# A change to a kernel

A Trainium2 kernel in Tile for eight cores. Each change is traced through the code before it is run; then its result is given, and at the end why.

## The inputs

From the reference program:

~~~python
D_MODEL = 1024
BATCH = 1
SEQ = 256
DEPTH = 2
N_Q_HEADS = 16
N_KV_HEADS = 2
HEAD_DIM = 64
WINDOW = 128
ATT_BLOCK = 128
GLA_HEADS = 4
GLA_DK = 128
GLA_DV = 256
GLA_RANK = 16
GLA_GATE_NORMALIZER = 16.0
GLA_CHUNK = 16
D_FF = 2816
N_MOD = 9
EPS = 1e-6
ATT_Q_W = N_Q_HEADS * HEAD_DIM
ATT_KV_W = N_KV_HEADS * HEAD_DIM
GLA_K_W = GLA_HEADS * GLA_DK
GLA_V_W = GLA_HEADS * GLA_DV
IN_SPLIT_SIZES = (ATT_Q_W, ATT_KV_W, ATT_KV_W, GLA_K_W, GLA_K_W, GLA_V_W, GLA_RANK, GLA_V_W, D_MODEL, D_MODEL)
IN_COLS = ATT_Q_W + 2 * ATT_KV_W + 2 * GLA_K_W + 2 * GLA_V_W + GLA_RANK + 2 * D_MODEL
kernel_name = 'hybrid_swa_gla_macaron_adaln'
_drawn_inputs = setup_float32
def setup_float32(seed: int = 0) -> dict:
    key = jax.random.key(0)
    ks = jax.random.split(key, 20)
    def w(k, shape, fan_in, gain=1.0):
        return jax.random.normal(k, shape, jnp.float32) * (gain * fan_in ** -0.5)
    def norm_gain(k, shape):
        return 1.0 + 0.02 * jax.random.normal(k, shape, jnp.float32)
    L = DEPTH
    return {
        'x': jax.random.normal(ks[0], (BATCH, SEQ, D_MODEL), jnp.float32),
        'c': jax.random.normal(ks[1], (BATCH, D_MODEL), jnp.float32),
        'ada_w': w(ks[2], (L, D_MODEL, N_MOD * D_MODEL), D_MODEL, 0.5),
        'ada_b': 0.02 * jax.random.normal(ks[3], (L, N_MOD * D_MODEL), jnp.float32),
        'norm1': norm_gain(ks[4], (L, D_MODEL)),
        'ffn1_w_in': w(ks[5], (L, D_MODEL, 2 * D_FF), D_MODEL),
        'ffn1_w_out': w(ks[6], (L, D_FF, D_MODEL), D_FF),
        'norm_mix': norm_gain(ks[7], (L, D_MODEL)),
        'mix_w_in': w(ks[8], (L, D_MODEL, IN_COLS), D_MODEL),
        'attn_sinks': jax.random.normal(ks[9], (L, N_Q_HEADS), jnp.float32),
        'gla_w_gate': w(ks[10], (L, GLA_RANK, GLA_K_W), GLA_RANK),
        'gla_b_gate': 0.1 * jax.random.normal(ks[11], (L, GLA_K_W), jnp.float32),
        'gla_out_norm': norm_gain(ks[12], (L, GLA_DV)),
        'mix_w_out': w(ks[13], (L, D_MODEL, D_MODEL), D_MODEL),
        'norm2': norm_gain(ks[14], (L, D_MODEL)),
        'ffn2_w_in': w(ks[15], (L, D_MODEL, 2 * D_FF), D_MODEL),
        'ffn2_w_out': w(ks[16], (L, D_FF, D_MODEL), D_FF),
        'final_norm': norm_gain(ks[17], (D_MODEL,)),
    }
def setup_float32(seed=0):
    import zlib
    import numpy as np
    out = dict(_drawn_inputs(seed))
    spreads = {}
    factors = {'norm1': 8.0,
     'norm_mix': 8.0,
     'attn_sinks': 64.0,
     'gla_b_gate': 7.801,
     'gla_out_norm': 8.0,
     'norm2': 8.0,
     'final_norm': 8.115}
    for name, (base, spread) in spreads.items():
        noise = np.random.default_rng([zlib.crc32(name.encode()), seed]).standard_normal(out[name].shape)
        drawn = base * np.exp(spread * noise) if base else spread * noise
        out[name] = __import__('jax').numpy.asarray(drawn.astype(out[name].dtype))
    for name, factor in factors.items():
        out[name] = (out[name] * factor).astype(out[name].dtype)
    return out
def setup_inputs():
    return {k: jnp.asarray(v).astype(jnp.bfloat16) for k, v in setup_float32(0).items()}
~~~

## The kernel

This version passes the check below. Parts that the changes do not touch are left out, as marked.

~~~python
import numpy as np
import concourse.bass as bass
from concourse import mybir
ALL = ("core_a", "core_b", "hbm")
G8 = [list(range(8))]
F32 = mybir.dt.float32
F16 = mybir.dt.float16
BF = mybir.dt.bfloat16
I32 = mybir.dt.int32
ACT = mybir.ActivationFunctionType
ALU = mybir.AluOpType
AX = mybir.AxisListType
EPS = 1e-6
D = 1024
FS = 352
W = 144
US = 16.0
def input_shard_spec():
    pair = ("core_a", "core_b")
    return {
        "x": (None, None, ALL),
        "norm1": (None, ALL),
        "norm_mix": (None, ALL),
        "norm2": (None, ALL),
        "final_norm": (ALL,),
        "ffn1_w_out": (None, ALL, None),
        "ffn2_w_out": (None, ALL, None),
        "attn_sinks": (None, ALL),
        "gla_w_gate": (None, None, pair),
        "gla_b_gate": (None, pair),
        "gla_out_norm": (None, "hbm"),
    }
def kernel(tc, ins, outs):
    nc = tc.nc
    from contextlib import ExitStack
    with ExitStack() as es:
        cst = es.enter_context(tc.sbuf_pool(name="cst", bufs=1))
        wpool = es.enter_context(tc.sbuf_pool(name="wts", bufs=1))
        rbuf = es.enter_context(tc.sbuf_pool(name="rbuf", bufs=1))
        wk = es.enter_context(tc.sbuf_pool(name="wk", bufs=2))
        xp = es.enter_context(tc.sbuf_pool(name="xp", bufs=1))
        pp = es.enter_context(tc.psum_pool(name="pp", bufs=1))
        v, a, pe, g, sp = nc.vector, nc.scalar, nc.tensor, nc.gpsimd, nc.sync
        shared = []
        def rb(shape, dt, name):
            t = rbuf.tile(shape, dt, name=name)
            shared.append(t[:])
            return t
        R = {}
# ... lines 50 to 52 left out
        def ssbuf(key, quad0):
            if quad0:
                t, q = sst[nslot[0]], 0
                nslot[0] += 1
            else:
                t, q = sst[nslot[1] // 3], 1 + nslot[1] % 3
                nslot[1] += 1
            R[key] = t[32 * q:32 * q + 8, :]
            P0[key] = 32 * q
# ... lines 62 to 77 left out
        sem_of = {k: cc.sems[i] for i, k in enumerate(R)}
        def gather(key, src, out=None, pat="R p f -> S p R f", a2a=False):
            out = (R[key] if key[0] in ("ss", "sg") else R[key][:]) if out is None else out
            kw = {"rearrange" if a2a else "repeat": pat}
            inc = cc.remote_dma_broadcast_einops(out, src, remote_sem=sem_of[key], **kw)
            cc.wait_inc(sem_of[key], inc, acquire=[out])
        EV = {}
        now = [0.0]
        pe_free = [0.0]
        banks = [pp.tile([128, 512], F32, name=f"bank{i}") for i in range(8)]
        free = list(banks)
        class St:
            def __init__(self, gen, clock, parent=None):
                self.gen, self.clock, self.parent = gen, clock, parent
                self.kids, self.block, self.send = 0, None, None
        streams = []
        def spawn(gen, clock=0.0, parent=None):
            streams.append(St(gen, clock, parent))
        def ready(st):
            if st.kids:
                return None
            if st.block is None:
                return st.clock
            kind, arg = st.block
            if kind == "until":
                t = EV.get(arg)
                return None if t is None else max(st.clock, t)
            return st.clock if len(free) >= arg else None
        def run():
            while streams:
                best = None
                for st in streams:
                    t = ready(st)
                    if t is not None and (best is None or t < best[0]):
                        best = (t, st)
                assert best is not None, [(s.block, s.clock) for s in streams]
                t, st = best
                st.clock = t
                val = None
                if st.block is not None and st.block[0] == "bank":
                    val = [free.pop(0) for _ in range(st.block[1])]
                st.block = None
                now[0] = t
                try:
                    y = st.gen.send(val)
                except StopIteration:
                    streams.remove(st)
                    if st.parent is not None:
                        st.parent.kids -= 1
                        st.parent.clock = max(st.parent.clock, st.clock)
                    continue
                if isinstance(y, list):
                    st.kids = len(y)
                    for gq in y:
                        spawn(gq, st.clock, st)
                elif isinstance(y, tuple) and y[0] == "pe":
                    pe_free[0] = max(st.clock, pe_free[0]) + y[1]
                    st.clock = pe_free[0]
                elif isinstance(y, tuple):
                    st.block = y
                else:
                    st.clock += y
        def done(key, d=0.0):
            EV[key] = now[0] + d
        pid_s = sp.partition_id()
        pid_a = a.partition_id()
        pid_v = v.partition_id()
        paced = []
        WINDOW = 3
        def load(out, in_):
            i = sp.dma_start(out=out, in_=in_)
            if len(paced) >= WINDOW:
                tc.add_manual_dep(
                    i.ins,
                    paced[-WINDOW].ins.name,
                    mybir.DependencyInfo(mybir.DependencyClass.Sync, mybir.DependencyReason.DATA),
                    reason="pace",
                )
            paced.append(i)
        vrow1 = cst.tile([12, 128], BF, name="vrow1")
        xrow = cst.tile([128, 2, 128], BF, name="xrow")
        a.dma_start(out=xrow[:], in_=ins["x"][0].rearrange("(t p) f -> p t f", p=128))
        a.dma_start(out=vrow1[0:8, :], in_=ins["c"][0].rearrange("(k p) -> k p", p=128))
        a.dma_start(out=vrow1[8:10, :], in_=ins["norm1"][:, :])
        a.dma_start(out=vrow1[10:12, :], in_=ins["ada_b"][0].rearrange("(j n) -> j n", n=1024)[0:2, bass.ds(pid_a * 128, 128)])
        ada01_t = wpool.tile([128, 2304], BF, name="ada", bufs=4)
        ada01 = ada01_t[:, 0:2048].rearrange("p (k j n) -> p k j n", k=8, j=2)
        for j in (1, 0):
            for kk in (0, 4):
                load(ada01[:, kk:kk + 4, j, :], ins["ada_w"][0].rearrange("(k p) n -> p k n", p=128)[:, kk:kk + 4, bass.ds(pid_s * 128 + j * 1024, 128)])
        vrow2 = cst.tile([32, 128], BF, name="vrow2")
        row = [0]
        def vec(src, n):
            r0 = row[0]
            a.dma_start(out=vrow2[r0:r0 + n, :], in_=src)
            row[0] += n
            return r0
        v_n = {1: vec(ins["norm_mix"][:, :], 2), 2: vec(ins["norm2"][:, :], 2)}
        v_fn = vec(ins["final_norm"][:].unsqueeze(0), 1)
        v_gn = vec(ins["gla_out_norm"][:, :], 2)
        v_bg = vec(ins["gla_b_gate"][:, :], 2)
        v_ab = {
            0: vec(ins["ada_b"][0, bass.ds(pid_a * 896 + 2048, 896)].rearrange("(j n) -> j n", n=128), 7),
            1: vec(ins["ada_b"][1, bass.ds(pid_a * 1152, 1152)].rearrange("(j n) -> j n", n=128), 9),
        }
        NV = row[0]
        sinkb = cst.tile([128, 2, 2], BF, name="sinkb")
        a.dma_start(out=sinkb[:], in_=ins["attn_sinks"][:, :].partition_broadcast(128))
        wg = cst.tile([128, 2, 128], BF, name="wg")
        a.dma_start(out=wg[64:80], in_=ins["gla_w_gate"][:, :, :].rearrange("l r n -> r l n"))
        ptab = np.zeros((8, 8, 1), np.float32)
        for r in range(8):
            for q in range(8):
                ptab[r, q, :] = 1.0 if r // 2 == q // 2 else 0.0
        ptab_d = nc.inline_tensor(ptab, name="pairtab")
        pairm = cst.tile([8, 1], F32, name="pairm")
        a.dma_start(out=pairm[:], in_=ptab_d[bass.ds(pid_a, 1)].squeeze(0))
        WT = {}
        def load_ffn_in(l, s):
            src = ins["ffn1_w_in" if s == 0 else "ffn2_w_in"][l]
            t = wpool.tile([128, 8, 2, FS], BF, name="wi", bufs=3)
            WT["wi", l, s] = t
            s3 = src.rearrange("(k p) n -> p k n", p=128)
            for kk in range(0, 8, 2):
                for gu in (0, 1):
                    load(t[:, kk:kk + 2, gu, :], s3[:, kk:kk + 2, bass.ds(pid_s * FS + gu * 2816, FS)])
                    yield 0.55
            done(("wi", l, s), 1.5)
        def load_ffn_out(l, s):
            src = ins["ffn1_w_out" if s == 0 else "ffn2_w_out"][l]
            t = wpool.tile([128, 3, 1024], BF, name="wo", bufs=2)
            WT["wo", l, s] = t
            v.memset(t[0:32, 2, :], 0.0)
            load(t[:, 0, :], src[0:128])
            yield 0.8
            load(t[:, 1, :], src[128:256])
            yield 0.8
            load(t[32:128, 2, :], src[256:352])
            yield 0.7
            done(("wo", l, s), 1.5)
        def load_ada(l):
            n = 896 if l == 0 else 1152
            off = 2048 if l == 0 else 0
            s3 = ins["ada_w"][l].rearrange("(k p) n -> p k n", p=128)
            WT["ada", l] = []
            for k in range(0, 8, 2):
                tb = wpool.tile([128, 2304], BF, name="ada", bufs=4)
                t = tb[:, 0:2 * n].rearrange("p (j n) -> p j n", j=2)
                for j in (0, 1):
                    load(t[:, j:j + 1, :], s3[:, k + j:k + j + 1, bass.ds(pid_s * n + off, n)])
                    yield 0.7 if l == 0 else 0.9
                WT["ada", l].append(t)
            done(("ada", l), 1.5)
        def load_slot(t, i, w, s3, col):
            for kk in (0, 4):
                load(t[:, kk:kk + 4, i, w], s3[:, kk:kk + 4, col])
                yield 0.73
        def load_mix(l):
            s3 = ins["mix_w_in"][l].rearrange("(k p) n -> p k n", p=128)
            T = [wpool.tile([128, 8, 3, 128], BF, name=f"wm{i}", bufs=1) for i in range(3)]
            WT["wm", l] = T
            full = slice(0, 128)
            v.memset(T[0][:, :, 0, 80:128], 0.0)
            load(T[0][:, :, 0, 64:80], s3[:, :, 3328:3344])
            yield 0.5
            yield from load_slot(T[0], 0, slice(0, 64), s3, bass.ds((pid_s >> 2) * 64 + 1152, 64))
            yield from load_slot(T[0], 1, full, s3, bass.ds((pid_s >> 1) * 128 + 1280, 128))
            yield from load_slot(T[0], 2, full, s3, bass.ds((pid_s >> 1) * 128 + 1792, 128))
            done(("wm", l, 0), 1.5)
            yield from load_slot(T[1], 0, full, s3, bass.ds(pid_s * 128 + 2304, 128))
            yield from load_slot(T[1], 1, full, s3, bass.ds(pid_s * 128, 128))
            yield from load_slot(T[1], 2, slice(0, 64), s3, bass.ds((pid_s >> 2) * 64 + 1024, 64))
            v.tensor_copy(T[1][:, :, 2, 64:128], T[1][:, :, 2, 0:64])
            done(("wm", l, 1), 1.5)
            yield from load_slot(T[2], 0, full, s3, bass.ds(pid_s * 128 + 3344, 128))
            yield from load_slot(T[2], 1, full, s3, bass.ds(pid_s * 128 + 4368, 128))
            yield from load_slot(T[2], 2, full, s3, bass.ds(pid_s * 128 + 5392, 128))
            done(("wm", l, 2), 1.5)
        def load_mix_out(l):
            t = wpool.tile([128, 8, 128], BF, name="wmo", bufs=2)
            WT["wmo", l] = t
            s3 = ins["mix_w_out"][l].rearrange("(k p) n -> p k n", p=128)
            for kk in (0, 4):
                load(t[:, kk:kk + 4, :], s3[:, kk:kk + 4, bass.ds(pid_s * 128, 128)])
                yield 0.73
            done(("wmo", l), 1.5)
        def loads():
            yield from load_ffn_in(0, 0)
            yield from load_ffn_out(0, 0)
            yield from load_ada(0)
            yield from load_mix(0)
            yield from load_mix_out(0)
            yield ("until", ("ada used", 0))
            yield from load_ada(1)
            yield from load_ffn_in(0, 2)
            yield ("until", ("o", 0, 0, 1))
            yield from load_ffn_out(0, 2)
            yield from load_ffn_in(1, 0)
            yield ("until", ("i", 0, 1, 1))
            yield from load_mix(1)
            yield ("until", ("o", 0, 2, 1))
            yield from load_ffn_out(1, 0)
            yield from load_mix_out(1)
            yield from load_ffn_in(1, 2)
            yield ("until", ("o", 1, 0, 1))
            yield from load_ffn_out(1, 2)
        one32 = cst.tile([128, 128], F32, name="one32")
        v.memset(one32[:], 1.0)
        oneb = cst.tile([128, 1], BF, name="oneb")
        v.memset(oneb[:], 1.0)
        oneh = cst.tile([128, 128], F16, name="oneh")
        v.memset(oneh[:], 1.0)
        nhalf = cst.tile([128, 1], F32, name="nhalf")
        v.memset(nhalf[:], -0.5)
        zerob = cst.tile([128, 128], BF, name="zerob")
        v.memset(zerob[:], 0.0)
        id32 = cst.tile([128, 128], F32, name="id32")
        g.affine_select(out=id32[:], in_=one32[:], pattern=[[-1, 128]], compare_op=ALU.is_equal, fill=0.0, base=0, channel_multiplier=1)
        idb = cst.tile([128, 128], BF, name="idb")
        v.tensor_copy(idb[:], id32[:])
        idh = cst.tile([128, 128], F16, name="idh")
        v.tensor_copy(idh[:], id32[:])
        dummy = cst.tile([1, 2], F32, name="dummy")
        v.memset(dummy[:], 0.0)
        def preload(func):
            a.activation(dummy[:, 0:1], dummy[:, 1:2], func)
        def tt(out, i0, i1, op):
            v.tensor_tensor(out, i0, i1, op)
        def stt(out, i0, s, i1, op0, op1):
            v.scalar_tensor_tensor(out, i0, s, i1, op0, op1)
        preload(ACT.Silu)
        X = {}
        xps = banks[0][:].bitcast(BF)
        for h in range(2):
            pe.transpose(xps[:, 128 * h:128 * h + 128], xrow[:, h, :], idb[:])
        for h in range(2):
            X[h] = xp.tile([128, 128], F32, name=f"x{h}", bufs=2)
            v.tensor_copy(X[h][:], xps[:, 128 * h:128 * h + 128])
        vp = banks[1][:].bitcast(BF)
        pe.transpose(vp[:, 0:12], vrow1[:], idb[0:12, 0:12])
        vc1 = cst.tile([128, 12], F32, name="vc1")
        v.tensor_copy(vc1[:], vp[:, 0:12])
        cond32 = cst.tile([128, 8], F32, name="cond32")
        a.activation(cond32[:], vc1[:, 0:8], ACT.Silu)
        cond = cst.tile([128, 8, 2], BF, name="cond")
        v.tensor_copy(cond[:, :, 0], cond32[:])
        v.tensor_tensor(cond[:, :, 1], cond32[:], cond[:, :, 0], ALU.subtract)
        nrm = cst.tile([128, 7], F32, name="nrm")
        v.tensor_scalar(nrm[:, 0:2], vc1[:, 8:10], 1.0 / US, None, ALU.mult)
        vc = cst.tile([128, NV], F32, name="vc")
        sink = cst.tile([128, 2, 2], F32, name="sink")
        nsink = cst.tile([128, 2, 2], F32, name="nsink")
        nbg = cst.tile([128, 2], F32, name="nbg")
        maskb = cst.tile([128, 256], BF, name="maskb")
        gmask = cst.tile([128, 128], F32, name="gmask")
        at16 = [cst.tile([128, 128], F16, name=f"at16{h}") for h in range(2)]
        qz = [cst.tile([128, 2, 128], F16, name=f"qz{h}") for h in range(2)]
        def late_consts():
            pe.transpose(vp[:, 128:128 + NV], vrow2[0:NV, :], idb[0:NV, 0:NV])
            v.tensor_copy(vc[:], vp[:, 128:128 + NV])
            v.tensor_scalar(nrm[:, 2:7], vc[:, 0:5], 1.0 / US, None, ALU.mult)
            v.tensor_scalar(nbg[:], vc[:, v_bg:v_bg + 2], -1.0, None, ALU.mult)
            v.tensor_copy(sink[:], sinkb[:])
            v.tensor_scalar(nsink[:], sink[:], -1.0, None, ALU.mult)
            g.affine_select(out=maskb[:, 128:256], in_=zerob[:], pattern=[[-1, 128]], compare_op=ALU.is_ge, fill=-1e30, base=0, channel_multiplier=1)
            g.affine_select(out=maskb[:, 0:128], in_=zerob[:], pattern=[[1, 128]], compare_op=ALU.is_gt, fill=-1e30, base=0, channel_multiplier=-1)
            g.affine_select(out=gmask[:], in_=one32[:], pattern=[[1, 128]], compare_op=ALU.is_ge, fill=0.0, base=0, channel_multiplier=-1)
            for h in range(2):
                v.memset(at16[h][:], 0.0)
                v.memset(qz[h][:], 0.0)
        NRM = lambda l, s: nrm[:, 2 * s + l:2 * s + l + 1]
        FN = nrm[:, 6:7]
        LAT = 2.2
        def wt(name, h, shape, dt, bufs=1):
            return wk.tile(shape, dt, name=f"{name}{h}", bufs=bufs)
        def send_row(key, h, src):
            sq = wt("sq", h, [128, 128], BF)
            a.activation(sq[:], src, ACT.Square)
            (b,) = yield ("bank", 1)
            pe.matmul(b[0:1, 0:128], oneb[:], sq[:], start=True, stop=True)
            srow = wt("srow", h, [1, 128], F32, 2)
            v.tensor_copy(srow[:], b[0:1, 0:128])
            free.append(b)
            gather(key, srow[:], pat="R p f -> S (R p) f")
        def rstd(rhs, key, c1, c2, h):
            bks = yield ("bank", 2)
            pe.matmul(bks[0][:, 0:1], R[key], rhs, start=True, stop=True)
            ms = wt("msc", h, [128, 2], F32, 2)
            v.tensor_scalar(ms[:, 0:1], bks[0][:, 0:1], c1, c2, ALU.mult, ALU.add)
            free.append(bks[0])
            g.tensor_tensor(ms[:, 1:2], ms[:, 0:1], nhalf[:], ALU.pow)
            dg = wt("dg", h, [128, 128], F16)
            v.tensor_scalar(dg[:], idh[:], ms[:, 1:2], None, ALU.mult)
            pe.matmul(bks[1][:, 0:128], oneh[:], dg[:], start=True, stop=True)
            return bks[1]
        def recv_ss(key, h):
            b = yield from rstd(one32[P0[key]:P0[key] + 8, 0:1], key, 1.0 / (D * US * US), EPS / (US * US), h)
            rs = wt("rs", h, [128, 128], F32)
            a.copy(rs[:], b[:, 0:128])
            free.append(b)
            return rs
        MOD = {}
        def ada_mm(block, nb, name, pet):
            (b,) = yield ("bank", 1)
            p = b[:, 0:2 * nb].rearrange("p (i t) -> p i t", t=2)
            for i in range(nb):
                for k in range(8):
                    pe.matmul(p[:, i, :], block(i, k), cond[:, k, :], start=(k == 0), stop=(k == 7))
                yield ("pe", pet)
            m = cst.tile([128, nb], F32, name=name)
            t = cst.tile([128, nb], F32, name=name + "t")
            v.tensor_copy(t[:], p[:, :, 0])
            tt(m[:], t[:], p[:, :, 1], ALU.add)
            free.append(b)
            return m
        def set_A(l, s, sc, sh):
            A = cst.tile([128, 1], F32, name=f"A{l}{s}")
            stt(A[:], sc, 1.0, NRM(l, s), ALU.add, ALU.mult)
            MOD["A", l, s] = A[:]
            MOD["sh", l, s] = sh
        def set_gA(l, s, nxt):
            t = cst.tile([128, 1], F32, name=f"gA{l}{s}")
            tt(t[:], MOD["g", l, s], MOD["A", nxt[0], nxt[1]] if nxt[0] < 2 else FN, ALU.mult)
            MOD["gA", l, s] = t[:]
        def ada_rest(l):
            yield ("until", ("ada", l))
            nb = 7 if l == 0 else 9
            tiles = WT["ada", l]
            m = yield from ada_mm(lambda i, k: tiles[k // 2][:, k % 2, 128 * i:128 * i + 128], nb, f"modp{l}", 0.45)
            done(("ada used", l))
            mb = cst.tile([128, nb], F32, name=f"modb{l}")
            tt(mb[:], m[:], vc[:, v_ab[l]:v_ab[l] + nb], ALU.add)
            gather(("mod", l), mb[:])
            yield 1.8
            own = cst.tile([128, nb], F32, name=f"own{l}")
            flat = R["mod", l][:].rearrange("p r i -> p (r i)").rearrange("p (j f) -> p j f", f=8)
            v.tensor_copy(own[:], flat[:, :, bass.ds(pid_v, 1)].rearrange("p j o -> p (j o)"))
            j0 = 2 if l == 0 else 0
            col = lambda j: own[:, j - j0:j - j0 + 1]
            if l == 1:
                set_A(l, 0, col(1), col(0))
            set_A(l, 1, col(4), col(3))
            set_A(l, 2, col(7), col(6))
            for s, j in ((0, 2), (2, 8)):
                gt = cst.tile([128, 1], F32, name=f"g{l}{s}")
                v.tensor_scalar(gt[:], col(j), 0.5, None, ALU.mult)
                MOD["g", l, s] = gt[:]
            MOD["g", l, 1] = col(5)
            set_gA(l, 0, (l, 1))
            set_gA(l, 1, (l, 2))
            if l == 1:
                set_gA(0, 2, (1, 0))
                set_gA(1, 2, (2, 0))
            done(("mod", l))
        def prep_x(l, s, h):
            nl, ns = (l, s + 1) if s < 2 else (l + 1, 0)
            yield ("until", ("mod", min(nl, 1)))
            xA = wt("xA", h, [128, 128], F32)
            v.tensor_scalar(xA[:], X[h][:], MOD["A", nl, ns] if nl < 2 else FN, None, ALU.mult)
            u = wt("us", h, [128, W], F16, 2)
            if h == 0 and nl < 2:
                a.copy(u[:, 128:129], MOD["sh", nl, ns])
            return xA, u, nl, ns
        def finish_x(l, s, h, prep, y, b):
            xA, u, nl, ns = prep
            n = 129 if h == 0 and nl < 2 else 128
            stt(u[:, 0:128], y, MOD["gA", l, s], xA[:], ALU.mult, ALU.add)
            key = ("u", nl, ns, h)
            gather(key, u[:, 0:n], out=R[key][:, :, 0:n])
            xn = xp.tile([128, 128], F32, name=f"x{h}", bufs=2)
            stt(xn[:], y, MOD["g", l, s], X[h][:], ALU.mult, ALU.add)
            X[h] = xn
            free.append(b)
            yield from send_row(("ss", nl, ns, h), h, xn[:])
            yield LAT
        def scaled(p, rs, n, name, h, bufs=1):
            t = wt(name, h, [128, 3, 128], F32, bufs)
            tt(t[:, 0:n, :], p[:, :, 0:128], rs[:, 0:128].unsqueeze(1).to_broadcast([128, n, 128]), ALU.mult)
            return t
        BIAS = {}
        def bias_of(key, p, h, n):
            if h == 0:
                b = cst.tile([128, n], F32, name="b_" + "".join(map(str, key)))
                v.tensor_copy(b[:], p[:, :, 128])
                BIAS[key] = b
                done(("bias",) + key)
            else:
                yield ("until", ("bias",) + key)
            return BIAS[key]
        OFF = (0, 128, FS - 128)
        def ffn(l, s, h):
# ... lines 469 to 471 left out
            N = 129 if h == 0 else 128
# ... lines 473 to 491 left out
            yield ("until", ("wo", l, s))
            wo = WT["wo", l, s]
            ys = wt("ys", h, [128, 8, 128], F16)
            bks = yield ("bank", 2)
            for q in range(2):
                p = bks[q][:].rearrange("p (j n) -> p j n", n=128)
                for j in range(4):
                    for m in range(3):
                        pe.matmul(p[:, j, :], wo[:, m, 128 * (4 * q + j):128 * (4 * q + j) + 128], hid[:, m, :], start=(m == 0), stop=(m == 2))
                yield ("pe", 0.8)
                a.copy(ys[:, 4 * q:4 * q + 2, :], p[:, 0:2, :])
                v.tensor_copy(ys[:, 4 * q + 2:4 * q + 4, :], p[:, 2:4, :])
                free.append(bks[q])
            yield 0.4
            gather(("y", l, s, h), ys[:], pat="R p S f -> S p R f", a2a=True)
            done(("o", l, s, h))
            prep = yield from prep_x(l, s, h)
            yield LAT
# ... lines 510 to 513 left out
            yield from finish_x(l, s, h, prep, b[:, 0:128], b)
        def to_tok(src, t):
            (b,) = yield ("bank", 1)
            p = b[:].bitcast(F16)[:, 0:128]
            pe.transpose(p, src, idh[:])
            a.copy(t[:], p)
            free.append(b)
        KALL, VTOK, STATE = {}, {}, {}
        def mixer(l, h):
            u = R["u", l, 1, h]
            N = 129 if h == 0 else 128
            T, Bv = [], []
            preload(ACT.Softplus)
            bk = []
            C = {}
            for q in range(3):
                yield ("until", ("wm", l, q))
                wm = WT["wm", l][q]
                (b,) = yield ("bank", 1)
                p = b[:, 0:396].rearrange("p (i n) -> p i n", n=132)
                bk.append((b, p))
                for i in range(3):
                    for k in range(8):
                        pe.matmul(p[:, i, 0:N], wm[:, k, i, :], u[:, k, 0:N], start=(k == 0), stop=(k == 7))
                    yield ("pe", 0.53)
                    if q == 2 and i == 0:
                        yield from gate_decay(l, h, C)
                if q == 0:
                    C["rs"] = yield from recv_ss(("ss", l, 1, h), h)
                bb = yield from bias_of((l, 1, q), p, h, 3)
                C["b", q] = bb
                C["t", q] = scaled(p, C["rs"], 3, f"t{q}", h)
                free.append(b)
                if q == 0:
                    C["vl"] = wt("vl", h, [128, 128], F16)
                    v.tensor_scalar(C["vl"][:], C["t", 0][:, 0, :], bb[:, 0:1], None, ALU.add)
                if q == 1:
                    C["vb"] = wt("vb", h, [128, 128], F16)
                    a.activation(C["vb"][:], C["t", 1][:, 0, :], ACT.Identity, bias=bb[:, 0:1])
            done(("i", l, 1, h))
            yield [gla(l, h, C), attn(l, h, C), gates(l, h, C)]
            P, osb, ya, sig = C["P"], C["osb"], C["ya"], C["sig"]
            rso = yield from rstd(pairm[:], ("sg", l, h), 1.0 / 256, EPS, h)
            yield 1.5
            stt(P[:], P[:], vc[:, v_gn + l:v_gn + l + 1], rso[:, 0:128], ALU.mult, ALU.mult)
            free.append(rso)
            m16 = wt("m16", h, [128, 128], F16)
            tt(m16[:], C["mg"][:], P[:], ALU.add)
            yield 0.6
            gather(("m", l, h), m16[:])
            prep = yield from prep_x(l, 1, h)
            yield ("until", ("wmo", l))
            yield LAT
            wmo = WT["wmo", l]
            (b,) = yield ("bank", 1)
            for k in range(8):
                pe.matmul(b[:, 0:128], wmo[:, k, :], R["m", l, h][:, k, :], start=(k == 0), stop=(k == 7))
            yield ("pe", 0.53)
            preload(ACT.Silu)
            yield from finish_x(l, 1, h, prep, b[:, 0:128], b)
        def gate_decay(l, h, C):
            (b,) = yield ("bank", 1)
            pe.matmul(b[:, 0:128], wg[64:80, l, :], C["vl"][64:80, :], start=True, stop=True)
            spl = wt("spl", h, [128, 128], F32)
            a.activation(spl[:], b[:, 0:128], ACT.Softplus, bias=nbg[:, l:l + 1], scale=-1.0)
            free.append(b)
            preload(ACT.Exp)
            C["Gc"] = wt("Gc", h, [128, 128], F32)
            v.tensor_tensor_scan(C["Gc"][:], one32[:], spl[:], 0.0, ALU.mult, ALU.add)
        def gla(l, h, C):
# ... lines 584 to 635 left out
            if h == 0:
# ... lines 637 to 646 left out
                STATE[l] = xp.tile([128, 128], F16, name="state")
# ... lines 648 to 651 left out
        def attn(l, h, C):
            t1, b1 = C["t", 1], C["b", 1]
            if h == 0:
                KALL[l] = xp.tile([128, 256], F16, name="kall")
# ... lines 656 to 662 left out
            VTOK[l, h] = xp.tile([128, 128], F16, name=f"vat{h}")
# ... lines 664 to 703 left out
            v.tensor_copy(pts[:, 1, 0:nk], pt[:, 1, 0:nk])
            free.append(b)
            yield 0.4
            (b,) = yield ("bank", 1)
# ... lines 708 to 711 left out
            yield 0.3
            yield ("until", ("sig", l, h))
            C["ya"] = None
            C["mg"] = wt("mg", h, [128, 128], F32)
            tt(C["mg"][:], b[:, 0:128], C["sig"][:, 1, :], ALU.mult)
            free.append(b)
            yield 0.3
        def gates(l, h, C):
# ... lines 720 to 728 left out
            C["sig"] = sig
            done(("sig", l, h), 0.3)
            P = wt("P", h, [128, 128], F32)
            yield 0.5
            stt(P[:], t2[:, 0, :], b2[:, 0:1], sig[:, 0, :], ALU.add, ALU.mult)
            yield 0.3
            tt(P[:], P[:], sig[:, 2, :], ALU.mult)
            yield ("until", ("osb", l, h))
            tt(P[:], P[:], C["osb"][:], ALU.mult)
            C["P"] = P
            yield 0.3
        free[:] = banks[2:]
        def start():
            for h in range(2):
                yield from send_row(("ss", 0, 0, h), h, X[h][:])
            m01 = yield from ada_mm(lambda i, k: ada01[:, k, i, :], 2, "m01", 0.4)
            m01b = cst.tile([128, 2], F32, name="m01b")
            tt(m01b[:], m01[:], vc1[:, 10:12], ALU.add)
            set_A(0, 0, m01b[:, 1:2], m01b[:, 0:1])
            for h in range(2):
                u = wt("us", h, [128, W], F16, 2)
                v.tensor_scalar(u[:, 0:128], X[h][:], MOD["A", 0, 0], None, ALU.mult)
                n = 128
                if h == 0:
                    v.tensor_copy(u[:, 128:129], MOD["sh", 0, 0])
                    n = 129
                gather(("u", 0, 0, h), u[:, 0:n], out=R["u", 0, 0, h][:, :, 0:n])
            late_consts()
            free.extend(banks[0:2])
            yield 6.0
            spawn(half(0), now[0])
            spawn(half(1), now[0] + 0.5)
            spawn(ada_rest(0), now[0])
            spawn(ada_rest(1), now[0])
        def half(h):
            for l in range(2):
                yield from ffn(l, 0, h)
                yield from mixer(l, h)
                yield from ffn(l, 2, h)
            key = ("ss", 2, 0, h)
            (b,) = yield ("bank", 1)
            pe.matmul(b[:, 0:1], R[key], one32[P0[key]:P0[key] + 8, 0:1], start=True, stop=True)
            ms = wt("msf", h, [128, 2], F32)
            v.tensor_scalar(ms[:, 0:1], b[:, 0:1], 1.0 / (D * US * US), EPS / (US * US), ALU.mult, ALU.add)
            free.append(b)
            g.tensor_tensor(ms[:, 1:2], ms[:, 0:1], nhalf[:], ALU.pow)
            (b,) = yield ("bank", 1)
            p = b[:].bitcast(F16).rearrange("p (r n) -> p r n", r=8)
            for r in range(8):
                pe.transpose(p[:, r, :], R["u", 2, 0, h][:, r, :], idh[:])
            yield ("pe", 0.6)
            ot = wt("ys", h, [128, 8, 128], BF)
            a.activation(ot[:, 0:4, :], p[:, 0:4, :], ACT.Copy, scale=ms[:, 1:2])
            v.tensor_scalar(ot[:, 4:8, :], p[:, 4:8, :], ms[:, 1:2], None, ALU.mult)
            sp.dma_start(out=outs[0][0, 128 * h:128 * h + 128, :], in_=ot[:].rearrange("p r f -> p (r f)"))
        spawn(loads(), 3.0)
        spawn(start(), 0.0)
        run()
~~~

## The check

Each version is built for the chip and then run in the instruction-level simulator with its race detector on. The run must end, and the outputs must be finite and agree with the reference within bounds. A version can fail by a data race, a semaphore race, a deadlock, NaN or inf, wrong values, a read of memory that it has not written, or a refusal by the build. The simulator fills memory that was never written with NaN and refuses most reads of bytes that still belong to an earlier tile. Tile gives a tile its slot at its first write; tiles of one tag take their slots in the order in which the code first writes them, while other ready work may be reordered; a deadlock over slots is found when the kernel is built.

## Change 1, to the kernel above

~~~diff
--- before.py
+++ after.py
@@ -15,6 +15,7 @@
 FS = 352
 W = 144
 US = 16.0
+MAN = {mybir.EngineType.Activation}
 def input_shard_spec():
     pair = ("core_a", "core_b")
     return {
@@ -154,22 +155,24 @@
                     reason="pace",
                 )
             paced.append(i)
-        vrow1 = cst.tile([12, 128], BF, name="vrow1")
+        vrow1 = cst.tile([10, 128], BF, name="vrow1")
+        vrow0 = cst.tile([2, 128], BF, name="vrow0")
         xrow = cst.tile([128, 2, 128], BF, name="xrow")
+        a.dma_start(out=vrow1[0:8, :], in_=ins["c"][0].rearrange("(k p) -> k p", p=128))
         a.dma_start(out=xrow[:], in_=ins["x"][0].rearrange("(t p) f -> p t f", p=128))
-        a.dma_start(out=vrow1[0:8, :], in_=ins["c"][0].rearrange("(k p) -> k p", p=128))
         a.dma_start(out=vrow1[8:10, :], in_=ins["norm1"][:, :])
-        a.dma_start(out=vrow1[10:12, :], in_=ins["ada_b"][0].rearrange("(j n) -> j n", n=1024)[0:2, bass.ds(pid_a * 128, 128)])
         ada01_t = wpool.tile([128, 2304], BF, name="ada", bufs=4)
         ada01 = ada01_t[:, 0:2048].rearrange("p (k j n) -> p k j n", k=8, j=2)
         for j in (1, 0):
             for kk in (0, 4):
                 load(ada01[:, kk:kk + 4, j, :], ins["ada_w"][0].rearrange("(k p) n -> p k n", p=128)[:, kk:kk + 4, bass.ds(pid_s * 128 + j * 1024, 128)])
+        sp.dma_start(out=vrow0[:], in_=ins["ada_b"][0].rearrange("(j n) -> j n", n=1024)[0:2, bass.ds(pid_s * 128, 128)])
         vrow2 = cst.tile([32, 128], BF, name="vrow2")
         row = [0]
+        small = []
         def vec(src, n):
             r0 = row[0]
-            a.dma_start(out=vrow2[r0:r0 + n, :], in_=src)
+            small.append((vrow2[r0:r0 + n, :], src))
             row[0] += n
             return r0
         v_n = {1: vec(ins["norm_mix"][:, :], 2), 2: vec(ins["norm2"][:, :], 2)}
@@ -177,37 +180,47 @@
         v_gn = vec(ins["gla_out_norm"][:, :], 2)
         v_bg = vec(ins["gla_b_gate"][:, :], 2)
         v_ab = {
-            0: vec(ins["ada_b"][0, bass.ds(pid_a * 896 + 2048, 896)].rearrange("(j n) -> j n", n=128), 7),
-            1: vec(ins["ada_b"][1, bass.ds(pid_a * 1152, 1152)].rearrange("(j n) -> j n", n=128), 9),
+            0: vec(ins["ada_b"][0, bass.ds(pid_s * 896 + 2048, 896)].rearrange("(j n) -> j n", n=128), 7),
+            1: vec(ins["ada_b"][1, bass.ds(pid_s * 1152, 1152)].rearrange("(j n) -> j n", n=128), 9),
         }
         NV = row[0]
         sinkb = cst.tile([128, 2, 2], BF, name="sinkb")
-        a.dma_start(out=sinkb[:], in_=ins["attn_sinks"][:, :].partition_broadcast(128))
+        small.append((sinkb[:], ins["attn_sinks"][:, :].partition_broadcast(128)))
         wg = cst.tile([128, 2, 128], BF, name="wg")
-        a.dma_start(out=wg[64:80], in_=ins["gla_w_gate"][:, :, :].rearrange("l r n -> r l n"))
+        small.append((wg[64:80], ins["gla_w_gate"][:, :, :].rearrange("l r n -> r l n")))
         ptab = np.zeros((8, 8, 1), np.float32)
         for r in range(8):
             for q in range(8):
                 ptab[r, q, :] = 1.0 if r // 2 == q // 2 else 0.0
         ptab_d = nc.inline_tensor(ptab, name="pairtab")
         pairm = cst.tile([8, 1], F32, name="pairm")
-        a.dma_start(out=pairm[:], in_=ptab_d[bass.ds(pid_a, 1)].squeeze(0))
+        small.append((pairm[:], ptab_d[bass.ds(pid_s, 1)].squeeze(0)))
         WT = {}
+        WO = [wpool.tile([128, 3, 1024], BF, name=f"wo{i}") for i in range(2)]
+        WM = [wpool.tile([128, 8, 3, 128], BF, name=f"wm{i}") for i in range(3)]
         def load_ffn_in(l, s):
             src = ins["ffn1_w_in" if s == 0 else "ffn2_w_in"][l]
             t = wpool.tile([128, 8, 2, FS], BF, name="wi", bufs=3)
             WT["wi", l, s] = t
             s3 = src.rearrange("(k p) n -> p k n", p=128)
+            if (l, s) == (0, 0):
+                while len(small) > 8:
+                    o_, i_ = small.pop(0)
+                    sp.dma_start(out=o_, in_=i_)
             for kk in range(0, 8, 2):
                 for gu in (0, 1):
                     load(t[:, kk:kk + 2, gu, :], s3[:, kk:kk + 2, bass.ds(pid_s * FS + gu * 2816, FS)])
+                    if small:
+                        o_, i_ = small.pop(0)
+                        sp.dma_start(out=o_, in_=i_)
+                        if not small:
+                            done("small", 2.0)
                     yield 0.55
             done(("wi", l, s), 1.5)
         def load_ffn_out(l, s):
             src = ins["ffn1_w_out" if s == 0 else "ffn2_w_out"][l]
-            t = wpool.tile([128, 3, 1024], BF, name="wo", bufs=2)
+            t = WO[s // 2]
             WT["wo", l, s] = t
-            v.memset(t[0:32, 2, :], 0.0)
             load(t[:, 0, :], src[0:128])
             yield 0.8
             load(t[:, 1, :], src[128:256])
@@ -223,21 +236,20 @@
             for k in range(0, 8, 2):
                 tb = wpool.tile([128, 2304], BF, name="ada", bufs=4)
                 t = tb[:, 0:2 * n].rearrange("p (j n) -> p j n", j=2)
+                WT["ada", l].append(t)
                 for j in (0, 1):
                     load(t[:, j:j + 1, :], s3[:, k + j:k + j + 1, bass.ds(pid_s * n + off, n)])
                     yield 0.7 if l == 0 else 0.9
-                WT["ada", l].append(t)
-            done(("ada", l), 1.5)
+                    done(("ada", l, k + j), 1.5)
         def load_slot(t, i, w, s3, col):
             for kk in (0, 4):
                 load(t[:, kk:kk + 4, i, w], s3[:, kk:kk + 4, col])
                 yield 0.73
         def load_mix(l):
             s3 = ins["mix_w_in"][l].rearrange("(k p) n -> p k n", p=128)
-            T = [wpool.tile([128, 8, 3, 128], BF, name=f"wm{i}", bufs=1) for i in range(3)]
+            T = WM
             WT["wm", l] = T
             full = slice(0, 128)
-            v.memset(T[0][:, :, 0, 80:128], 0.0)
             load(T[0][:, :, 0, 64:80], s3[:, :, 3328:3344])
             yield 0.5
             yield from load_slot(T[0], 0, slice(0, 64), s3, bass.ds((pid_s >> 2) * 64 + 1152, 64))
@@ -247,7 +259,6 @@
             yield from load_slot(T[1], 0, full, s3, bass.ds(pid_s * 128 + 2304, 128))
             yield from load_slot(T[1], 1, full, s3, bass.ds(pid_s * 128, 128))
             yield from load_slot(T[1], 2, slice(0, 64), s3, bass.ds((pid_s >> 2) * 64 + 1024, 64))
-            v.tensor_copy(T[1][:, :, 2, 64:128], T[1][:, :, 2, 0:64])
             done(("wm", l, 1), 1.5)
             yield from load_slot(T[2], 0, full, s3, bass.ds(pid_s * 128 + 3344, 128))
             yield from load_slot(T[2], 1, full, s3, bass.ds(pid_s * 128 + 4368, 128))
@@ -263,8 +274,8 @@
             done(("wmo", l), 1.5)
         def loads():
             yield from load_ffn_in(0, 0)
+            yield from load_ada(0)
             yield from load_ffn_out(0, 0)
-            yield from load_ada(0)
             yield from load_mix(0)
             yield from load_mix_out(0)
             yield ("until", ("ada used", 0))
@@ -281,6 +292,8 @@
             yield from load_ffn_in(1, 2)
             yield ("until", ("o", 1, 0, 1))
             yield from load_ffn_out(1, 2)
+        def preload(func):
+            a.activation(dummy[:, 0:1], dummy[:, 1:2], func)
         one32 = cst.tile([128, 128], F32, name="one32")
         v.memset(one32[:], 1.0)
         oneb = cst.tile([128, 1], BF, name="oneb")
@@ -298,14 +311,16 @@
         idh = cst.tile([128, 128], F16, name="idh")
         v.tensor_copy(idh[:], id32[:])
         dummy = cst.tile([1, 2], F32, name="dummy")
-        v.memset(dummy[:], 0.0)
-        def preload(func):
-            a.activation(dummy[:, 0:1], dummy[:, 1:2], func)
+        g.memset(dummy[:], 0.0)
+        preload(ACT.Silu)
         def tt(out, i0, i1, op):
             v.tensor_tensor(out, i0, i1, op)
         def stt(out, i0, s, i1, op0, op1):
             v.scalar_tensor_tensor(out, i0, s, i1, op0, op1)
-        preload(ACT.Silu)
+        vp = banks[1][:].bitcast(BF)
+        pe.transpose(vp[:, 0:10], vrow1[:], idb[0:10, 0:10])
+        vc1 = cst.tile([128, 12], F32, name="vc1")
+        v.tensor_copy(vc1[:, 0:10], vp[:, 0:10])
         X = {}
         xps = banks[0][:].bitcast(BF)
         for h in range(2):
@@ -313,10 +328,6 @@
         for h in range(2):
             X[h] = xp.tile([128, 128], F32, name=f"x{h}", bufs=2)
             v.tensor_copy(X[h][:], xps[:, 128 * h:128 * h + 128])
-        vp = banks[1][:].bitcast(BF)
-        pe.transpose(vp[:, 0:12], vrow1[:], idb[0:12, 0:12])
-        vc1 = cst.tile([128, 12], F32, name="vc1")
-        v.tensor_copy(vc1[:], vp[:, 0:12])
         cond32 = cst.tile([128, 8], F32, name="cond32")
         a.activation(cond32[:], vc1[:, 0:8], ACT.Silu)
         cond = cst.tile([128, 8, 2], BF, name="cond")
@@ -333,6 +344,10 @@
         at16 = [cst.tile([128, 128], F16, name=f"at16{h}") for h in range(2)]
         qz = [cst.tile([128, 2, 128], F16, name=f"qz{h}") for h in range(2)]
         def late_consts():
+            yield ("until", "small")
+            for i in range(2):
+                g.memset(WO[i][0:32, 2, :], 0.0)
+            g.memset(WM[0][:, :, 0, 80:128], 0.0)
             pe.transpose(vp[:, 128:128 + NV], vrow2[0:NV, :], idb[0:NV, 0:NV])
             v.tensor_copy(vc[:], vp[:, 128:128 + NV])
             v.tensor_scalar(nrm[:, 2:7], vc[:, 0:5], 1.0 / US, None, ALU.mult)
@@ -345,6 +360,8 @@
             for h in range(2):
                 v.memset(at16[h][:], 0.0)
                 v.memset(qz[h][:], 0.0)
+            done("consts", 0.5)
+            free.extend(banks[0:2])
         NRM = lambda l, s: nrm[:, 2 * s + l:2 * s + l + 1]
         FN = nrm[:, 6:7]
         LAT = 2.2
@@ -377,12 +394,15 @@
             free.append(b)
             return rs
         MOD = {}
-        def ada_mm(block, nb, name, pet):
+        def ada_mm(block, nb, name, pet, wait=None):
             (b,) = yield ("bank", 1)
             p = b[:, 0:2 * nb].rearrange("p (i t) -> p i t", t=2)
-            for i in range(nb):
-                for k in range(8):
-                    pe.matmul(p[:, i, :], block(i, k), cond[:, k, :], start=(k == 0), stop=(k == 7))
+            pe.matmul(b[:, 0:2 * nb], zerob[:], zerob[:, 0:2 * nb], start=True, stop=False)
+            for k in range(8):
+                if wait is not None:
+                    yield ("until", wait + (k,))
+                for i in range(nb):
+                    pe.matmul(p[:, i, :], block(i, k), cond[:, k, :], start=False, stop=(k == 7 and i == nb - 1))
                 yield ("pe", pet)
             m = cst.tile([128, nb], F32, name=name)
             t = cst.tile([128, nb], F32, name=name + "t")
@@ -400,10 +420,11 @@
             tt(t[:], MOD["g", l, s], MOD["A", nxt[0], nxt[1]] if nxt[0] < 2 else FN, ALU.mult)
             MOD["gA", l, s] = t[:]
         def ada_rest(l):
-            yield ("until", ("ada", l))
+            yield ("until", ("ada", l, 0))
             nb = 7 if l == 0 else 9
             tiles = WT["ada", l]
-            m = yield from ada_mm(lambda i, k: tiles[k // 2][:, k % 2, 128 * i:128 * i + 128], nb, f"modp{l}", 0.45)
+            yield ("until", "consts")
+            m = yield from ada_mm(lambda i, k: tiles[k // 2][:, k % 2, 128 * i:128 * i + 128], nb, f"modp{l}", 0.4, ("ada", l))
             done(("ada used", l))
             mb = cst.tile([128, nb], F32, name=f"modb{l}")
             tt(mb[:], m[:], vc[:, v_ab[l]:v_ab[l] + nb], ALU.add)
@@ -529,12 +550,15 @@
             for q in range(3):
                 yield ("until", ("wm", l, q))
                 wm = WT["wm", l][q]
+                if q == 1 and h == 0:
+                    v.tensor_copy(wm[:, :, 2, 64:128], wm[:, :, 2, 0:64])
                 (b,) = yield ("bank", 1)
                 p = b[:, 0:396].rearrange("p (i n) -> p i n", n=132)
                 bk.append((b, p))
                 for i in range(3):
                     for k in range(8):
-                        pe.matmul(p[:, i, 0:N], wm[:, k, i, :], u[:, k, 0:N], start=(k == 0), stop=(k == 7))
+                        w = wm[:, k, i, :]
+                        pe.matmul(p[:, i, 0:N], w, u[:, k, 0:N], start=(k == 0), stop=(k == 7))
                     yield ("pe", 0.53)
                     if q == 2 and i == 0:
                         yield from gate_decay(l, h, C)
@@ -741,7 +765,9 @@
         def start():
             for h in range(2):
                 yield from send_row(("ss", 0, 0, h), h, X[h][:])
-            m01 = yield from ada_mm(lambda i, k: ada01[:, k, i, :], 2, "m01", 0.4)
+            m01 = yield from ada_mm(lambda i, k: ada01[:, k, i, :], 2, "m01", 0.1)
+            pe.transpose(vp[:, 64:66], vrow0[:], idb[0:2, 0:2])
+            v.tensor_copy(vc1[:, 10:12], vp[:, 64:66])
             m01b = cst.tile([128, 2], F32, name="m01b")
             tt(m01b[:], m01[:], vc1[:, 10:12], ALU.add)
             set_A(0, 0, m01b[:, 1:2], m01b[:, 0:1])
@@ -753,9 +779,8 @@
                     v.tensor_copy(u[:, 128:129], MOD["sh", 0, 0])
                     n = 129
                 gather(("u", 0, 0, h), u[:, 0:n], out=R["u", 0, 0, h][:, :, 0:n])
-            late_consts()
-            free.extend(banks[0:2])
-            yield 6.0
+            spawn(late_consts(), now[0])
+            yield 2.0
             spawn(half(0), now[0])
             spawn(half(1), now[0] + 0.5)
             spawn(ada_rest(0), now[0])
@@ -781,6 +806,7 @@
             a.activation(ot[:, 0:4, :], p[:, 0:4, :], ACT.Copy, scale=ms[:, 1:2])
             v.tensor_scalar(ot[:, 4:8, :], p[:, 4:8, :], ms[:, 1:2], None, ALU.mult)
             sp.dma_start(out=outs[0][0, 128 * h:128 * h + 128, :], in_=ot[:].rearrange("p r f -> p (r f)"))
-        spawn(loads(), 3.0)
-        spawn(start(), 0.0)
-        run()
+        spawn(loads(), 6.0)
+        spawn(start(), 6.0)
+        with tc.manual_schedule(engines=MAN):
+            run()
~~~

### Trace

1. The hunks in order.
- `MAN` names the Activation engine.
- `vrow1` shrinks to 10 rows, and the new `vrow0` [2,128] is filled from `sp`.
- The small vectors move from `a.dma_start` to a list `small`, later issued on `sp` with `pid_s`.
- `WO` (2 tiles) and `WM` (3 tiles) become persistent under their own tags. The per-load memsets and the column copy leave the loaders.
- `load_ada` appends early and signals each k. `load_ada(0)` moves ahead of `load_ffn_out(0,0)`.
- `preload`, `dummy` and the `vp` transpose move.
- `late_consts` becomes a stream that does the memsets and frees banks 0 and 1.
- `ada_mm` is k-outer, with a zero matmul first. `ada_rest` waits on new events.
- The mixer copies `WM[1]`'s columns at q == 1, h == 0.
- `start` transposes `vrow0`. `run()` sits under `manual_schedule`.

2. Small loads. There are seven `vec` calls (2+2+1+2+2+7+9 = 25 rows of 32) plus `sinkb`, `wg` and `pairm`, ten in all. Does every one get issued? `while len(small) > 8` pops two. The loop has 4×2 = 8 trips and pops one each, so the last trip empties the list and runs `done("small", 2.0)`. Loads start at 6.0, so the last trip is at 6.0+7×0.55 = 9.85 and the event is at 11.85. `pid_s` goes with `sp`, so each register is on its issuing engine. Every later reader of these bytes is written after the DMA or behind "consts"; this closes.

3. `vrow0` and `vc1`. `pe.transpose(vp[:, 0:10], vrow1[:], idb[0:10, 0:10])` gives columns 0 to 9. `vc1[:, 0:10]` feeds `cond32` (0:8) and `nrm` (8:10). Who writes `vc1[:, 10:12]`? `v.tensor_copy(vc1[:, 10:12], vp[:, 64:66])` does, ahead of the `tt` that reads it. The transposes write 10 and 2 elements at even starts. The Trainium skill's PSUM page says 2-byte transposes write pairs as whole words, so both land cleanly. The 25-column one spills a zero into column 153, which nobody reads.

4. Bank 1 lifetime. `free[:] = banks[2:]` keeps banks 0 and 1 out of the pool. The `vrow0` transpose precedes `spawn(late_consts(), now[0])`, and `free.extend(banks[0:2])` follows the last read of `vp` there. Nobody else can be given bank 1 before that. Six banks serve `start`, which holds one at a time.

5. The k-outer sum. Does interleaving the nb columns break accumulation? The opening matmul `zerob[:] × zerob[:, 0:2 * nb]` with `start=True` writes zeros over columns 0:2nb (4, 14 or 18) on 128 partitions and sets their bits. Each later matmul has `start=False` and adds. The bank is held until `free.append(b)`, so no other `start=True` clears it. The last `stop` is at k = 7, i = nb-1. `zerob` is memset earlier, and its operands are bf16 like `cond` and the weights.

6. Events of `load_ada`. The wait is `("ada", l, k)`, and the signal is `("ada", l, k + j)` for k = 0,2,4,6 and j = 0,1, giving keys 0 to 7. `tiles[k // 2]` is evaluated after the event, and the append precedes the load. At k = 0 the list exists; at k = 7 it has four entries. The wait on the old key `("ada", l)` is gone with its signal in the printed code.

7. Tag "ada", 4 slots. `ada01_t` is first, then four tiles for layer 0, so the fourth needs `ada01_t` released. Its last readers are the m01 matmuls, written at about 6.8, while the fourth tile's load is written at about 10.4+6×0.7 = 14.6. Those matmuls need only earlier `ada01` loads and `cond`, so the `sp` queue waits on nothing behind itself. Layer 1 starts after `("ada used", 0)`, when all eight k of layer 0 have been issued. No cycle.

8. `WO`. The loads go (0,0)→0, (0,2)→1, (1,0)→0, (1,2)→1. Is rows 0:32 of block 2 zero before the first matmul reads it? The memset is written when `late_consts` resumes at 11.85. The `wo` event comes after `load_ada(0)` (16.0) and 2.3 more, plus 1.5, at about 19.8. The loader only writes `t[32:128, 2, :]`, so the zeros survive into layer 1. Reload of `WO[0]` follows `("o", 0, 2, 1)`, and of `WO[1]` follows `("o", 1, 0, 1)`. Half 1 gets there only past the mixer's bias events of half 0, so the old readers are already written.

9. `WM[0]`. Columns 80:128 are zeroed in `late_consts`, and the loads write 64:80 and 0:64 only. The mixer follows `prep_x`, which waits `("mod", ...)`, which follows "consts". The memset therefore precedes every read. Space is unchanged: two `wo` and three `wm` tiles as before.

10. `WM[1]` columns 64:128 of slot 2 are now written only by half 0. Could half 1 issue its q = 1 matmuls first and read columns not yet written? At q = 0, half 1 stops in `yield ("until", ("bias",) + key)`, whose event carries half 0's clock at that moment. After it, half 0 runs without a yield to `yield ("until", ("wm", l, 1))`. Half 1 comes to the same wait with a clock no smaller. On a tie `t < best[0]` keeps the earlier list entry, and half 0 was spawned first. On resuming, half 0 writes the copy before any further yield. So the copy precedes half 1's matmuls in both layers. This is the sharpest suspicion, and it closes.

11. Layer 1's reload. `load_mix(1)` waits `("i", 0, 1, 1)`. Half 1 passes q = 2 only after half 0's q = 2 bias, so both halves' layer 0 reads are written. The copy for l = 1 then rereads fresh columns 0:64.

12. `dummy` and `preload`. `g.memset(dummy[:], 0.0)` precedes `preload(ACT.Silu)`, and the function looks up `dummy` only when called. On GpSimd the added memsets touch SBUF alone, which is legal.

13. Fixed ACT order. Can holding Activation to written order make a cycle? The written order follows the event stepping, in which producers precede consumers in every place traced. Each slot's old readers also precede its next first write. Inner lines of `ffn`, `gla`, `attn` and `gates` are left out, so their ACT instructions cannot be checked. The diff does not touch `attn`, `gla`, `gates` or `ffn`.

14. Weighing. No fault followed from any printed line. The riskiest new access is half 1's read of the copied `wm[:, :, 2, 64:128]`, closed by the `("bias",) + key` wait together with the tie rule `t < best[0]`. The remaining doubt is the fixed Activation order, where a deadlock would be the likeliest failure. The forecast is a pass.

Verdict before the run: it passes the check (chance of passing: 77 in 100).

### Result

The version passed the check.

## Why change 1 passed

A near version read memory that it had not written, or went out of bounds:

~~~text
concourse.bass_interp.WorkerFailure: Worker process crashed during simulation: 1 (exit code 1), 2 (exit code 1), 3 (exit code 1), 4 (exit code 1), 5 (exit code 1), 6 (exit code 1), 7 (exit code 1), 8 (exit code 1)
Worker 1 raised RuntimeError: Attempt to read data for sbuf tensor sinkb_175 (id: 44) accessed memory that's uninitialized
(The other workers' errors are in this exception's `raised`, and on stderr.)
~~~

From that version to this one:

~~~diff
--- before.py
+++ after.py
@@ -214,4 +214,6 @@
                         o_, i_ = small.pop(0)
                         sp.dma_start(out=o_, in_=i_)
+                        if not small:
+                            done("small", 2.0)
                     yield 0.55
             done(("wi", l, s), 1.5)
@@ -343,4 +345,5 @@
         qz = [cst.tile([128, 2, 128], F16, name=f"qz{h}") for h in range(2)]
         def late_consts():
+            yield ("until", "small")
             for i in range(2):
                 g.memset(WO[i][0:32, 2, :], 0.0)
@@ -358,4 +361,6 @@
                 v.memset(at16[h][:], 0.0)
                 v.memset(qz[h][:], 0.0)
+            done("consts", 0.5)
+            free.extend(banks[0:2])
         NRM = lambda l, s: nrm[:, 2 * s + l:2 * s + l + 1]
         FN = nrm[:, 6:7]
@@ -393,9 +398,10 @@
             (b,) = yield ("bank", 1)
             p = b[:, 0:2 * nb].rearrange("p (i t) -> p i t", t=2)
+            pe.matmul(b[:, 0:2 * nb], zerob[:], zerob[:, 0:2 * nb], start=True, stop=False)
             for k in range(8):
                 if wait is not None:
                     yield ("until", wait + (k,))
                 for i in range(nb):
-                    pe.matmul(p[:, i, :], block(i, k), cond[:, k, :], start=(k == 0 and i == 0), stop=(k == 7))
+                    pe.matmul(p[:, i, :], block(i, k), cond[:, k, :], start=False, stop=(k == 7 and i == nb - 1))
                 yield ("pe", pet)
             m = cst.tile([128, nb], F32, name=name)
@@ -418,4 +424,5 @@
             nb = 7 if l == 0 else 9
             tiles = WT["ada", l]
+            yield ("until", "consts")
             m = yield from ada_mm(lambda i, k: tiles[k // 2][:, k % 2, 128 * i:128 * i + 128], nb, f"modp{l}", 0.4, ("ada", l))
             done(("ada used", l))
@@ -773,7 +780,6 @@
                     n = 129
                 gather(("u", 0, 0, h), u[:, 0:n], out=R["u", 0, 0, h][:, :, 0:n])
-            late_consts()
-            free.extend(banks[0:2])
-            yield 6.0
+            spawn(late_consts(), now[0])
+            yield 2.0
             spawn(half(0), now[0])
             spawn(half(1), now[0] + 0.5)
~~~

The place that could most easily break is the read of the small vectors, because the generator order fixes which instruction is written first. `small` holds ten entries. `sinkb` is the eighth, popped on the sixth loop trip, at 6.0 + 5×0.55 = 8.75.

In the near version `late_consts()` was called directly in `start`, after eight `ada_mm` steps of 0.1, near 6.8. By then two entries before the loop and two trips had been issued, four of ten. So `v.tensor_copy(sink[:], sinkb[:])` was written before the DMA that fills `sinkb`. Tile could not order it after a write that did not yet exist. The message names `sinkb` as uninitialized. The later rows of `vrow2` stood in the same danger, though the message does not name them.

The passing version spawns `late_consts`, whose first line is `yield ("until", "small")`. The event comes from `done("small", 2.0)` on the eighth trip, 9.85 + 2.0 = 11.85, so all ten DMAs are already in the program. Since `start` no longer runs the constants itself, `done("consts", 0.5)` and the wait on it in `ada_rest` keep `vc` and `nrm[:, 2:7]` written before their readers, and banks 0 and 1 return only at the end of `late_consts`.

The rule comes from the code's scheduler and the message. The `ada_mm` lines that also differ do not touch `sinkb`, and the message says nothing of them.

The trace in hindsight. The forecast was right. Step 2 decided it, with step 8's resume at 11.85; both figures recount. Step 14 named the `wm` copy as the riskiest access instead, and the near run shows the `sinkb` read was the one that broke.

Step 8's reason is false in part: "Half 1 gets there only past the mixer's bias events of half 0, so the old readers are already written." That holds for `WO[0]`. For `WO[1]` the old readers are in `ffn(0, 2)`, after the layer 0 mixer, and half 1 waits for the layer 1 mixer events only after `("o", 1, 0, 1)`; the printed lines leave that order to the omitted part of `ffn`.

Step 13 left the manual Activation order open; the pass settles that for the build and the simulator, and a chip was not run.

To carry over. When loads become a paced list issued by one generator, check that every reader in another generator waits for an event signalled after the last load of the bytes it reads has been written, since Tile can only order a read behind a write already in the program.
